# A change to a kernel

A Trainium2 kernel in Tile for eight cores. Each change is traced through the code before it is run; then its result is given, and at the end why.

## The inputs

From the reference program:

~~~python
D_MODEL = 1024
BATCH = 1
SEQ = 1024
DEPTH = 1
HEAD_DIM = 64
D_MIX = D_MODEL
GM_GROUPS = 4
GM_WIDTH = GM_GROUPS * HEAD_DIM
GM_CHUNK = 128
NSA_HEADS = 8
NSA_KV_HEADS = 2
NSA_WIDTH = NSA_HEADS * HEAD_DIM
NSA_KV_WIDTH = NSA_KV_HEADS * HEAD_DIM
CMP_BLOCK = 32
CMP_STRIDE = 16
CMP_HIDDEN = 2 * HEAD_DIM
SLC_BLOCK = 64
N_SLC = 16
WINDOW = 512
Q_BLOCK = 128
N_BRANCH = 3
HG_HEADS = 4
HG_WIDTH = HG_HEADS * HEAD_DIM
HG_CHUNK = 64
N_GROUPS = 4
EXPERTS_PER_GROUP = 4
N_EXPERTS = N_GROUPS * EXPERTS_PER_GROUP
TOP_K = 2
D_EXPERT = 512
IN_SPLITS = (GM_WIDTH, GM_WIDTH, NSA_WIDTH) + (NSA_KV_WIDTH,) * 6 + (N_BRANCH * NSA_HEADS,) + (HG_WIDTH,) * 4
IN_COLS = 2 * GM_WIDTH + NSA_WIDTH + 6 * NSA_KV_WIDTH + N_BRANCH * NSA_HEADS + 4 * HG_WIDTH
DEEPNORM_ALPHA = (2.0 * DEPTH) ** 0.25
DEEPNORM_BETA = (8.0 * DEPTH) ** -0.25
LN_EPS = 1e-5
RMS_EPS = 1e-6
NEG_INF = -1e30
FORCE_SELECT = 1e4
kernel_name = 'hybrid_gmlp_nsa_hgrn2_hmoe_deepnorm'
~~~

The reference program's inputs, by name, type and shape, before any split over the cores:

~~~text
x: bfloat16 [1, 1024, 1024]
w_in: bfloat16 [1, 1024, 2840]
gm_v_gain: bfloat16 [1, 256]
gm_v_bias: bfloat16 [1, 256]
gm_w_s: bfloat16 [1, 4, 128, 128]
gm_b_s: bfloat16 [1, 4, 128]
cmp_pos: bfloat16 [1, 2, 32, 64]
cmp_w1: bfloat16 [1, 2, 2048, 128]
cmp_w2: bfloat16 [1, 2, 128, 64]
nsa_gate_b: bfloat16 [1, 24]
hg_lower: bfloat16 [1, 256]
out_gain: bfloat16 [1, 1024]
w_out: bfloat16 [1, 1024, 1024]
ln1_g: bfloat16 [1, 1024]
ln1_b: bfloat16 [1, 1024]
router_group_w: bfloat16 [1, 1024, 4]
router_group_b: bfloat16 [1, 4]
router_expert_w: bfloat16 [1, 1024, 16]
router_expert_b: bfloat16 [1, 16]
exp_w_gate: bfloat16 [1, 16, 1024, 512]
exp_w_up: bfloat16 [1, 16, 1024, 512]
exp_w_down: bfloat16 [1, 16, 512, 1024]
ln2_g: bfloat16 [1, 1024]
ln2_b: bfloat16 [1, 1024]
~~~

## The kernel

This version passes the check below. Parts that the changes do not touch are left out, as marked.

~~~python
import numpy as np
import ml_dtypes
from concourse import mybir, bass
BF = mybir.dt.bfloat16
F32 = mybir.dt.float32
AF = mybir.ActivationFunctionType
OP = mybir.AluOpType
AX = mybir.AxisListType
G8 = [list(range(8))]
NEG = -1e30
ALPHA = 2.0 ** 0.25
LEVELS = (128, 64, 32, 16, 8, 4, 2)
C_ID, C_PT = 0, 128
C_FL, C_EO = 640, 656
C_CQ, C_CK, C_WQ, C_WK, C_TR, C_CMQ = [672 + 128 * i for i in range(6)]
C_HM = 1440
C_CMK = C_HM + 1024
C_IO = C_CMK + 1024
C_TS, C_ON, C_PR, C_R32, C_T11 = C_IO + 256, C_IO + 384, C_IO + 512, C_IO + 536, C_IO + 568
C_END = C_T11 + 11
Q0, K0, W0, X0, VS0, VW0, G0, SW = 0, 128, 256, 384, 512, 577, 642, 648
NT, NT0 = 11, 8
def _consts():
# ... lines 24 to 49 left out
    t[65, C_PT + W0:C_PT + W0 + 128] = 1
    t[66, C_PT + 384:C_PT + 512] = 1
    t[:, C_FL:C_FL + 8] = 1
    t[:64, C_EO] = 1
    t[64:, C_EO + 1] = 1
    t[:, C_R32:C_R32 + 32] = np.where(np.arange(32) % 8 == 0, 0, 1)[None, :]
    t[:, C_T11:C_T11 + 11] = 128 * np.arange(11)[None, :]
    return t.astype(ml_dtypes.bfloat16)
def input_shard_spec():
    return {}
def kernel(tc, ins, outs):
    nc = tc.nc
    out = outs[0]
    V, A, P, T, S = nc.vector, nc.scalar, nc.gpsimd, nc.tensor, nc.sync
    pid = nc.partition_id()
    grp = pid // 2
    par = pid % 2
    ctab = nc.inline_tensor(_consts(), name="ctab")
    w_in = ins["w_in"][0]
    from contextlib import ExitStack
    es = ExitStack()
    with es:
        const = es.enter_context(tc.sbuf_pool(name="const", bufs=1))
        es1 = ExitStack()
        ph1 = es1.enter_context(tc.sbuf_pool(name="ph1", bufs=1))
        wk = es1.enter_context(tc.sbuf_pool(name="wk", bufs=2))
        psw = es1.enter_context(tc.psum_pool(name="psw", bufs=5))
        pss = es1.enter_context(tc.psum_pool(name="pss", bufs=3))
        def bank():
            return psw.tile([128, 512], F32, name="bank", tag="bank")
        def big():
            return psb.tile([128, 1024], F32, name="big", tag="big")
        def small(shape=(128, 512), dt=F32):
            return pss.tile(list(shape), dt, name="small", tag="small")
        ct = const.tile([128, C_END], BF, name="ct")
        xown = const.tile([128, 1024], BF, name="xown")
        wbig = const.tile([128, 24576], BF, name="wbig")
        chunks = []
        o_ = 0
        for c0, c1 in ((512, 1024), (1024, 1408), (1408, 1816), (1816, 2328), (2328, 2840), (0, 512)):
            chunks.append((c0, c1, wbig[:, o_:o_ + 8 * (c1 - c0)].rearrange("p (k c) -> p k c", k=8)))
            o_ += 8 * (c1 - c0)
        def win(k, a, b):
            for c0, c1, v in chunks:
                if c0 <= a and b <= c1:
                    return v[:, k, a - c0:b - c0]
            raise ValueError((a, b))
        ident = ct[:, C_ID:C_ID + 128]
        def wload(c0, c1, eng=S):
            v = [v for a, b, v in chunks if (a, b) == (c0, c1)][0]
            eng.dma_start(out=v, in_=w_in[:, c0:c1].rearrange("(k p) c -> p k c", p=128))
        S.dma_start(out=xown[:], in_=ins["x"][0][bass.ds(pid * 128, 128), :])
        A.dma_start(out=ct[:, 0:C_CQ], in_=ctab[:, 0:C_CQ])
        wload(512, 1024)
        wload(1024, 1408)
        wload(1408, 1816)
        pos = ph1.tile([32, 128], BF, name="pos")
        S.dma_start(out=pos[:].rearrange("l (w d) -> l w d", w=2), in_=ins["cmp_pos"][0].rearrange("w l d -> l w d"))
        w2 = ph1.tile([128, 2, 64], BF, name="w2")
        S.dma_start(out=w2[:], in_=ins["cmp_w2"][0].rearrange("w h d -> h w d"))
        gb = ph1.tile([128, 3], BF, name="gb")
        S.dma_start(out=gb[:], in_=ins["nsa_gate_b"][0:1, bass.ds(pid * 3, 3)].broadcast_to([128, 3]))
        w1 = ph1.tile([128, 32, 128], BF, name="w1")
# ... lines 113 to 115 left out
        ws = ph1.tile([128, 4, 128], BF, name="ws")
        bs = ph1.tile([128, 4], BF, name="bs")
        gvg = ph1.tile([128, 256], BF, name="gvg")
        gvb = ph1.tile([128, 256], BF, name="gvb")
        gain = ph1.tile([128, 5], BF, name="gain")
        og = ins["out_gain"]
        xTo = ph1.tile([128, 1024], BF, name="xTo")
        ps = small((128, 1024), BF)
        for k in range(8):
            T.transpose(ps[:, k * 128:(k + 1) * 128], xown[:, k * 128:(k + 1) * 128], ident)
        V.tensor_copy(xTo[:], ps[:])
        xt = lambda k: xTo[:, k * 128:(k + 1) * 128]
        snd = ph1.tile([128, 8, SW], BF, name="snd")
        P.tensor_copy(snd[64:128, :, 0:384], ct[64:128, C_PT:C_PT + 384].unsqueeze(1).broadcast_to([64, 8, 384]))
# ... lines 130 to 132 left out
        half = const.tile([128, 32], F32, name="half")
        P.memset(half[:], -0.5)
        kca = ph1.tile([128, 128], BF, name="kca")
        P.memset(kca[0:64, :], 0.0)
        P.tensor_copy(kca[64:128, :], ct[64:128, C_PT + 384:C_PT + 512])
        hh = ph1.tile([128, 2, 64], BF, name="hh")
        P.memset(hh[:], 0.0)
        vca = ph1.tile([128, 65], BF, name="vca")
        P.memset(vca[:], 0.0)
        P.memset(vca[:, 64:65], 1.0)
        rst = ph1.tile([128, 256], F32, name="rst")
        P.memset(rst[:], 1.0)
        P.memset(rst[:].rearrange("p (j t) -> p j t", j=2)[:, :, 0:1], 0.0)
        def rep(ap, n=4):
            return ap.unsqueeze(1).broadcast_to([ap.shape[0], n, ap.shape[1]])
        def a_proj1():
            ps = small()
            for j in range(4):
                for k in range(8):
                    T.matmul(ps[:, j * 128:(j + 1) * 128], lhsT=win(k, 512 + j * 128, 640 + j * 128), rhs=xt(k), start=(k == 0), stop=(k == 7))
            p3 = ps[:].rearrange("p (j t) -> p j t", j=4)
            A.activation(snd[0:64, 0::2, Q0:Q0 + 128], p3[0:64], AF.Copy, scale=0.125)
            V.tensor_scalar(snd[0:64, 1::2, Q0:Q0 + 128], p3[64:128], 0.125, None, OP.mult)
        def a_proj2():
            ps = small()
            for k in range(8):
                T.matmul(ps[:, 256:384], lhsT=win(k, 1280, 1408), rhs=xt(k), start=(k == 0), stop=(k == 7))
# ... lines 160 to 168 left out
        def a_proj3():
            ps = small()
            for k in range(8):
                T.matmul(ps[:, 0:128], lhsT=xt(k), rhs=win(k, 1408, 1536), start=(k == 0), stop=(k == 7))
            for k in range(8):
                T.matmul(ps[:, 128:280], lhsT=xt(k), rhs=win(k, 1664, 1816), start=(k == 0), stop=(k == 7))
            ps2 = small()
            for k in range(8):
                T.matmul(ps2[:, 0:128], lhsT=win(k, 1536, 1664), rhs=xt(k), start=(k == 0), stop=(k == 7))
# ... lines 178 to 180 left out
            V.tensor_copy(snd[:, :, G0:G0 + 3], ps[:, 256:280].rearrange("p (h b) -> p h b", b=3))
            V.tensor_copy(snd[0:64, 0:4, W0:W0 + 128], rep(ps2[0:64, 0:128]))
            A.copy(snd[0:64, 4:8, W0:W0 + 128], rep(ps2[64:128, 0:128]))
        def norm_stats(src, n, eps):
            sq = wk.tile([128, 4, 64], F32, name="sq")
            P.tensor_tensor(sq[:, 0:n], src, src, OP.mult)
            ss = wk.tile([128, 8], F32, name="ss")
            V.tensor_reduce(ss[:, 0:n], sq[:, 0:n], AX.X, OP.add)
            V.tensor_scalar(ss[:, 0:n], ss[:, 0:n], 1.0 / 64, eps, OP.mult, OP.add)
            P.tensor_tensor(ss[:, 0:n], ss[:, 0:n], half[:, 0:n], OP.pow)
            return ss[:, 0:n]
        def bc(ap, n):
            return ap.unsqueeze(2).broadcast_to([128, n, 64])
        q2 = ph1.tile([128, 256], BF, name="q2")
        ff = ph1.tile([128, 256], F32, name="ff")
        hio = ph1.tile([128, 2, 4, 64], BF, name="hio")
        k2 = ph1.tile([128, 256], BF, name="k2")
        bn = ph1.tile([128, 256], F32, name="bn")
        ybl = ph1.tile([128, 2, 4, 64], BF, name="ybl")
        gx = ph1.tile([128, 2, 4, 64], BF, name="gx")
        vpid = nc.vector.partition_id()
        flag = ph1.tile([128, 1], F32, name="flag")
        V.tensor_copy(flag[:], ct[:, bass.ds(vpid % 2 + C_EO, 1)])
        cfl = ph1.tile([128, 8], F32, name="cfl")
        V.tensor_copy(cfl[:], ct[:, bass.ds(C_FL + 8 - vpid, 8)])
        def hg_proj():
            ps = small()
            for j in range(4):
                for k in range(8):
                    T.matmul(ps[:, j * 128:(j + 1) * 128], lhsT=win(k, 1816 + j * 128, 1944 + j * 128), rhs=xt(k), start=(k == 0), stop=(k == 7))
            A.copy(q2[:], ps[:, 0:256])
            V.tensor_copy(ff[:], ps[:, 256:512])
            ps = small()
            for k in range(8):
                T.matmul(ps[:], lhsT=xt(k), rhs=win(k, 2328, 2840), start=(k == 0), stop=(k == 7))
            A.copy(hio[:].rearrange("p a h d -> p (a h d)"), ps[:])
        gxf = ph1.tile([128, 512], F32, name="gxf")
        gxt = ph1.tile([128, 512], F32, name="gxt")
        def gm_a():
            ps = small()
            for k in range(8):
                T.matmul(ps[:], lhsT=xt(k), rhs=win(k, 0, 512), start=(k == 0), stop=(k == 7))
            A.copy(gxf[:], ps[:])
            P.tensor_tensor(gxt[:], gxf[:], gxf[:], OP.mult)
        def gm_b():
            V.tensor_scalar(gxt[:], gxt[:], 0.044715, 1.0, OP.mult, OP.add)
            P.tensor_tensor(gxt[:], gxt[:], gxf[:], OP.mult)
        def gm_c():
            A.activation(gxt[:], gxt[:], AF.Tanh, scale=0.7978845608028654)
            A.mul(gxf[:], gxf[:], 0.5)
        def gm_d():
            V.tensor_copy(gx[0:1, 0, 0, 0:1], kca[0:1, 0:1])
            V.scalar_tensor_tensor(gx[:].rearrange("p a h d -> p (a h d)"), gxt[:], 1.0, gxf[:], OP.add, OP.mult)
            V.tensor_reduce(mu[:], gx[:, 1], AX.X, OP.add)
            V.tensor_scalar(mu[:], mu[:], 1.0 / 64, None, OP.mult)
            P.tensor_tensor(gc[:], gx[:, 1], bc(mu[:], 4), OP.subtract)
        mu = ph1.tile([128, 4], F32, name="mu")
        gc = ph1.tile([128, 4, 64], F32, name="gc")
        gvn = ph1.tile([128, 4, 64], BF, name="gvn")
        yg = ph1.tile([128, 4, 64], F32, name="yg")
        def hg_decay():
            sp = wk.tile([128, 256], F32, name="sp", bufs=1)
            A.activation(sp[:], ff[:], AF.Softplus, scale=-1.0)
            V.tensor_tensor_scan(bn[:], rst[:], sp[:], 0.0, OP.mult, OP.add)
            P.tensor_tensor(sp[:], ff[:], sp[:], OP.add)
            A.activation(k2[:], sp[:], AF.Exp, scale=-1.0)
        wl = [ph1.tile([128, 256], BF, name=f"W{l}") for l in range(7)]
        def hg_level(l):
            B = LEVELS[l]
            nb, h = 256 // B, B // 2
            v3 = lambda ap: ap.rearrange("p (n b) -> p n b", b=B)
            b3 = v3(bn[:, 0:256])
            ref = b3[:, :, h - 1:h].broadcast_to([128, nb, h])
            D3 = v3(wk.tile([128, 256], F32, name="hD")[:])
            P.tensor_tensor(D3[:, :, 0:h], b3[:, :, 0:h], ref, OP.subtract)
            V.tensor_tensor(D3[:, :, h:], ref, b3[:, :, h:], OP.subtract)
            E3 = v3(wk.tile([128, 256], BF, name="hE")[:])
            A.activation(E3, D3, AF.Exp)
            W3 = v3(wl[l][:])
            P.tensor_tensor(W3[:, :, 0:h], E3[:, :, 0:h], v3(k2[:, 0:256])[:, :, 0:h], OP.mult)
            V.tensor_tensor(W3[:, :, h:], E3[:, :, h:], v3(q2[:])[:, :, h:], OP.mult)
        Eq = ph1.tile([128, 256], BF, name="Eq")
        us = ph1.tile([128, 130], F32, name="us")
        b4 = bn[:].rearrange("p (j t) -> p j t", j=2)
        def hg_state_prep():
            Dk = wk.tile([128, 256], F32, name="hD")
            V.tensor_tensor(Dk[:].rearrange("p (j t) -> p j t", j=2), b4, b4[:, :, 127:128].broadcast_to([128, 2, 128]), OP.subtract)
            Ek = wk.tile([128, 256], BF, name="hE")
            A.activation(Ek[:], Dk[:], AF.Exp)
            kd = wk.tile([128, 256], BF, name="kd", bufs=1)
            V.tensor_tensor(kd[:], Ek[:], k2[:], OP.mult)
            A.activation(us[:, 128:130].unsqueeze(2), b4[:, :, 127:128], AF.Exp, scale=-1.0)
            pk = small((128, 1024), BF)
            for j in range(2):
                T.transpose(pk[:, j * 128:(j + 1) * 128], kd[:, j * 128:(j + 1) * 128], ident)
            kdT = wk.tile([128, 256], BF, name="kdT", bufs=1)
            V.tensor_copy(kdT[:], pk[:, 0:256])
            pu = small()
            for h in range(4):
                p_, q_ = h // 2, h % 2
                T.matmul(pu[q_ * 64:q_ * 64 + 64, p_ * 64:p_ * 64 + 64], lhsT=kdT[:, p_ * 128 + q_ * 64:p_ * 128 + q_ * 64 + 64], rhs=hio[:, 0, h, :], start=True, stop=True)
            V.tensor_copy(us[:, 0:128], pu[:, 0:128])
            A.activation(Eq[:], bn[:, 0:256], AF.Exp, scale=-1.0)
            P.tensor_tensor(Eq[:], Eq[:], q2[:], OP.mult)
        hm = ct[:, C_HM:C_HM + 1024]
        yh = ph1.tile([128, 4, 64], F32, name="yh")
        def hg_chunk(h):
            jj, qd = h // 2, h % 2
            r = slice(qd * 64, qd * 64 + 64)
            js = slice(jj * 128, (jj + 1) * 128)
            am = wk.tile([128, 1024], BF, name="am")
            for u in range(2):
                pa = bank()
                for l in range(4 * u, 4 * u + 4):
                    a_, b_ = (wl[l], wl[l]) if l < 7 else (k2, q2)
                    T.matmul(pa[:, (l % 4) * 128:(l % 4 + 1) * 128], lhsT=a_[r, js], rhs=b_[r, js], start=True, stop=True)
                V.tensor_tensor(am[:, u * 512:(u + 1) * 512], pa[:], hm[:, u * 512:(u + 1) * 512], OP.mult)
            po = small()
            for l in range(8):
                T.matmul(po[:, 0:64], lhsT=am[:, l * 128:(l + 1) * 128], rhs=hio[:, 0, h, :], start=(l == 0), stop=(l == 7))
            A.copy(yh[:, h, :], po[:, 0:64])
        a_proj1()
        a_proj2()
        a_proj3()
        posT = ph1.tile([128, 32], BF, name="posT")
        ps = small((128, 1024), BF)
        T.transpose(ps[:, 0:32], pos[:, :], ident[0:32, 0:32])
        V.tensor_copy(posT[:], ps[:, 0:32])
        pbs = ph1.tile([128, 2], F32, name="pbs")
        for w in range(2):
            r = slice(w * 64, (w + 1) * 64)
            pb = small()
            for l in range(32):
                T.matmul(pb[:, 0:1], lhsT=w1[r, l, :], rhs=posT[r, l:l + 1], start=(l == 0), stop=(l == 31))
            V.tensor_copy(pbs[:, w:w + 1], pb[:, 0:1])
        rcva = ph1.tile([128, 8, SW], BF, name="rcva")
        with tc.collective(replica_groups=G8, shared_outs=[rcva[:]], sems=1) as cc_:
            (sem,) = cc_.sems
            inc = cc_.remote_dma_broadcast_einops(rcva[:].bitcast(F32), snd[:].bitcast(F32), remote_sem=sem, rearrange="R p S f -> S p R f")
            cc_.wait_inc(sem, inc, acquire=[rcva[:]])
        def gate(dst, src):
            P.tensor_copy(dst, src)
        r0 = rcva[0:1, 0, X0:X0 + 1]
        sl = snd[0:1, 0, G0:G0 + 1]
# ... lines 325 to 345 left out
        uga = ph1.tile([128, 8, 130], F32, name="uga")
        def u_gather():
            with tc.collective(replica_groups=G8, shared_outs=[uga[:]], sems=1) as cc_:
                (sem,) = cc_.sems
                inc = cc_.remote_dma_broadcast_einops(uga[:], us[:], remote_sem=sem, repeat="R p f -> S p R f")
                cc_.wait_inc(sem, inc, acquire=[uga[:]])
        xg = nc.dram_tensor("xg", [1024, 1024], BF)
        sc = nc.dram_tensor("sc", [1024, 1024], BF)
        zt = const.tile([128, 1024], BF, name="zt")
        P.memset(zt[:], 0.0)
        wo = const.tile([128, 8, 1024], BF, name="wo")
        lnp = const.tile([128, 4, 1024], BF, name="lnp")
        rw = const.tile([128, 8, 20], BF, name="rw")
        rb = const.tile([128, 20], BF, name="rb")
        ewgu = wbig[:, 0:16384].rearrange("p (e k c) -> p e k c", e=4, k=8)
        ewd = wbig[:, 16384:24576].rearrange("p (e m c) -> p e m c", e=4, m=2)
        def late_loads():
            for d_ in (wo[0:1, 0, 0:1], lnp[0:1, 0, 0:1], lnp[0:1, 1, 0:1], lnp[0:1, 2, 0:1], lnp[0:1, 3, 0:1], rw[0:1, 0, 0:1], rw[0:1, 0, 4:5]):
                gate(d_, r0)
            S.dma_start(out=wo[:], in_=ins["w_out"][0].rearrange("(k p) d -> p k d", p=128))
            for i, n in enumerate(("ln1_g", "ln1_b", "ln2_g", "ln2_b")):
                S.dma_start(out=lnp[:, i, :], in_=ins[n][0:1, :].broadcast_to([128, 1024]))
            with nc.allow_non_contiguous_dma(reason="router"):
                S.dma_start(out=rw[:, :, 0:4], in_=ins["router_group_w"][0].rearrange("(k p) c -> p k c", p=128))
                S.dma_start(out=rw[:, :, 4:20], in_=ins["router_expert_w"][0].rearrange("(k p) c -> p k c", p=128))
            S.dma_start(out=rb[:, 0:4], in_=ins["router_group_b"][0:1, :].broadcast_to([128, 4]))
            S.dma_start(out=rb[:, 4:20], in_=ins["router_expert_b"][0:1, :].broadcast_to([128, 16]))
        def zero_sc():
            S.dma_start(out=sc[:].rearrange("(t p) d -> p t d", p=128), in_=zt[:].unsqueeze(1).broadcast_to([128, 8, 1024]))
        def expert_loads():
            for g in range(4):
                for d_ in (ewgu[0:1, g, 0, 0:1], ewgu[0:1, g, 0, 256:257], ewd[0:1, g, 0, 0:1]):
                    gate(d_, r0)
                ex_ = bass.ds(grp + 4 * g, 1)
                hc = bass.ds(par * 256, 256)
                S.dma_start(out=ewgu[:, g, :, 0:256], in_=ins["exp_w_gate"][0][ex_, :, hc].rearrange("e (k p) c -> p (e k) c", p=128))
                S.dma_start(out=ewgu[:, g, :, 256:512], in_=ins["exp_w_up"][0][ex_, :, hc].rearrange("e (k p) c -> p (e k) c", p=128))
                S.dma_start(out=ewd[:, g], in_=ins["exp_w_down"][0][ex_, hc, :].rearrange("e (k p) c -> p (e k) c", p=128))
        late_loads()
        sb = ph1.tile([128, 2, 64], BF, name="sb")
        dm = ph1.tile([128, 8, 2], F32, name="dm")
        om = ph1.tile([128, 8], F32, name="om")
        um = ph1.tile([128, 7, 2, 64], F32, name="um")
        def st_a():
            cb = cfl[:].unsqueeze(2)
            P.tensor_tensor(um[:].rearrange("p c j v -> p c (j v)"), uga[:, 0:7, 0:128], cfl[:, 0:7].unsqueeze(2).broadcast_to([128, 7, 128]), OP.mult)
            V.tensor_scalar(om[:], cfl[:], -1.0, 1.0, OP.mult, OP.add)
            V.tensor_tensor(dm[:], uga[:, :, 128:130], cb.broadcast_to([128, 8, 2]), OP.mult)
            V.tensor_tensor(dm[:], dm[:], om[:].unsqueeze(2).broadcast_to([128, 8, 2]), OP.add)
        def st_b(cs):
            for c in cs:
                for j in range(2):
                    V.scalar_tensor_tensor(um[:, c, j, :], um[:, c - 1, j, :], dm[:, c, j:j + 1], um[:, c, j, :], OP.mult, OP.add)
        def st_c():
            V.tensor_copy(sb[:], um[:, 6])
        ccx = ph1.tile([128, 1024], BF, name="ccx")
        V.tensor_copy(ccx[:].rearrange("p (r t) -> p r t", r=8), rcva[:, :, X0:X0 + 128])
        gt = ph1.tile([128, 8, 3], F32, name="gt")
        V.tensor_tensor(gt[:], rcva[:, :, G0:G0 + 3], gb[:].unsqueeze(1).broadcast_to([128, 8, 3]), OP.add)
        def gelu(dst, x, tmp):
            V.scalar_tensor_tensor(tmp, x, 0.044715, x, OP.mult, OP.mult)
            V.scalar_tensor_tensor(tmp, tmp, 1.0, x, OP.add, OP.mult)
            A.activation(tmp, tmp, AF.Tanh, scale=0.7978845608028654)
            V.scalar_tensor_tensor(dst, tmp, 1.0, x, OP.add, OP.mult)
        def compress(w):
            r = slice(w * 64, (w + 1) * 64)
            ph = small()
            for l in range(32):
                T.matmul(ph[:, 0:63], lhsT=w1[r, l, :], rhs=ccx[r, l:l + 62 * 16 + 1:16], start=(l == 0), stop=(l == 31))
            cx = wk.tile([128, 2, 64], F32, name="cx")
            V.tensor_scalar(cx[:, 0, 0:63], ph[:, 0:63], pbs[:, w:w + 1], None, OP.add)
            gelu(hh[:, w, 0:63], cx[:, 0, 0:63], cx[:, 1, 0:63])
            pc = small()
            if w == 0:
                T.matmul(pc[0:64, 0:63], lhsT=w2[:, 0, :], rhs=hh[:, 0, 0:63], start=True, stop=True)
                V.tensor_scalar(kca[0:64, 0:63], pc[0:64, 0:63], 0.5, None, OP.mult)
            else:
                T.matmul(pc[0:63, 64:128], lhsT=hh[:, 1, 0:63], rhs=w2[:, 1, :], start=True, stop=True)
                V.tensor_scalar(vca[0:63, 0:64], pc[0:63, 64:128], 0.5, None, OP.mult)
        compress(0)
        A.activation(gt[:], gt[:], AF.Tanh, scale=0.5)
        V.tensor_scalar(gt[:], gt[:], 0.5, 0.5, OP.mult, OP.add)
        rv = ph1.tile([128, 1], F32, name="rv")
        P.memset(rv[:], 1.0)
        P.affine_select(out=rv[:], in_=rv[:], pattern=[[0, 1]], compare_op=OP.is_ge, fill=0.0, base=-31, channel_multiplier=1)
        V.tensor_tensor(gt[:, 0, 0:1], gt[:, 0, 0:1], rv[:], OP.mult)
        yT = const.tile([128, 4, 128], BF, name="yT")
        gainf = ph1.tile([128, 5], F32, name="gainf")
        def loc_T(a):
            pt = small((128, 1024), BF)
            for k in range(2):
                T.transpose(pt[:, k * 128:(k + 1) * 128], ybl[:, a].rearrange("p h d -> p (h d)")[:, k * 128:(k + 1) * 128], ident)
            for k in range(2):
                V.tensor_scalar(yT[:, 2 * a + k, :], pt[:, k * 128:(k + 1) * 128], gainf[:, 2 * a + k:2 * a + k + 1], None, OP.mult)
        ssb = ph1.tile([128, 3, 4], F32, name="ssb")
        sqb = ph1.tile([128, 3, 4, 64], F32, name="sqb")
        th = ph1.tile([128, 4, 64], F32, name="th")
        def sq_(i, src):
            P.tensor_tensor(sqb[:, i], src, src, OP.mult)
        def ms_(i, eps):
            V.tensor_reduce(ssb[:, i], sqb[:, i], AX.X, OP.add)
            V.tensor_scalar(ssb[:, i], ssb[:, i], 1.0 / 64, eps, OP.mult, OP.add)
            P.tensor_tensor(ssb[:, i], ssb[:, i], half[:, 0:4], OP.pow)
        def ho_a():
            for q_ in range(2):
                r = slice(q_ * 64, q_ * 64 + 64)
                pi = small()
                for j in range(2):
                    T.matmul(pi[:, j * 64:(j + 1) * 64], lhsT=Eq[r, j * 128:(j + 1) * 128], rhs=sb[r, j, :], start=True, stop=True)
                V.tensor_tensor(yh[:, q_::2, :], yh[:, q_::2, :], pi[:, 0:128].rearrange("p (j d) -> p j d", j=2), OP.add)
            sq_(0, yh[:])
        def ho_b():
            A.activation(th[:], hio[:, 1], AF.Tanh, scale=0.5)
            V.scalar_tensor_tensor(th[:], th[:], 1.0, hio[:, 1], OP.add, OP.mult)
        def ho_c():
            V.tensor_scalar(ssb[:, 0], ssb[:, 0], 0.5, None, OP.mult)
            V.tensor_tensor(yh[:], yh[:], bc(ssb[:, 0], 4), OP.mult)
            V.tensor_tensor(ybl[:, 1], yh[:], th[:], OP.mult)
        wsT = ph1.tile([128, 4, 128], BF, name="wsT")
        def gm_w():
            pw = small((128, 1024), BF)
            for g in range(4):
                T.transpose(pw[:, g * 128:(g + 1) * 128], ws[:, g, :], ident)
            V.tensor_tensor(wsT[:], pw[:, 0:512].rearrange("p (g t) -> p g t", g=4), ct[:, C_TR:C_TR + 128].unsqueeze(1).broadcast_to([128, 4, 128]), OP.mult)
        def gm_e():
            V.tensor_tensor(gvn[:], gc[:], bc(ssb[:, 1], 4), OP.mult)
            P.tensor_tensor(gvn[:], gvn[:], gvg[:].rearrange("p (g d) -> p g d", g=4), OP.mult)
            P.tensor_tensor(gvn[:], gvn[:], gvb[:].rearrange("p (g d) -> p g d", g=4), OP.add)
        def gm_f():
            pz = small()
            for g in range(4):
                T.matmul(pz[:, g * 64:(g + 1) * 64], lhsT=wsT[:, g, :], rhs=gvn[:, g, :], start=True, stop=True)
            V.tensor_tensor(yg[:], pz[:, 0:256].rearrange("p (g d) -> p g d", g=4), bs[:].unsqueeze(2).broadcast_to([128, 4, 64]), OP.add)
            P.tensor_tensor(yg[:], yg[:], gx[:, 0], OP.mult)
        def gm_g():
            V.tensor_tensor(ybl[:, 0], yg[:], bc(ssb[:, 2], 4), OP.mult)
        ycat = ph1.tile([128, 8, 65], F32, name="ycat")
        P.memset(ycat[:, :, 64:65], 8e-3)
        ybf = ph1.tile([128, 8, 128], BF, name="ybf")
        sq8 = ph1.tile([128, 8], F32, name="sq8")
        q_ = lambda c: rcva[:, c, Q0:Q0 + 128]
        kk = lambda o, a, b: rcva[:, a:b, o:o + 128]
        n3 = lambda ap: ap.rearrange("p (n k) -> p n k", k=128)
        def s_piece(blocks, c):
            ps = bank()
            i = 0
            while i < len(blocks):
                o, k, m = blocks[i]
                n = 1
                if m is None:
                    while i + n < len(blocks) and blocks[i + n] == (o, k + n, None):
                        n += 1
                d_ = ps[:, i * 128:(i + n) * 128]
                T.matmul(n3(d_), lhsT=q_(c), rhs=kk(o, k, k + n), start=True, stop=(m is None))
                if m is not None:
                    T.matmul(d_, lhsT=ident, rhs=ct[:, m:m + 128], start=False, stop=True)
                i += n
            return ps
        def att_max(c):
            lo = max(0, c - 4)
            slc = [(K0, k, None if k < c else C_CQ) for k in range(c + 1)]
            wn = [(W0, k, C_CQ if k == c else (C_WQ if c >= 4 and k == lo else None)) for k in range(lo, c + 1)]
            mx = wk.tile([128, 2, 2], F32, name="mx")
            mb = wk.tile([128, 3], BF, name="mb")
            for b_, bl in enumerate((slc, wn)):
                for i in range(0, len(bl), 4):
                    pcs = bl[i:i + 4]
                    ps = s_piece(pcs, c)
                    V.tensor_reduce(mx[:, i // 4, b_:b_ + 1] if c >= 4 else mb[:, b_:b_ + 1], ps[:, 0:len(pcs) * 128], AX.X, OP.max)
            ps = bank()
            T.matmul(ps[:, 0:63], lhsT=q_(c), rhs=kca[:, 0:63], start=True, stop=False)
            T.matmul(ps[:, 0:63], lhsT=ident, rhs=ct[:, C_CMQ + 56 - 8 * c:C_CMQ + 56 - 8 * c + 63], start=False, stop=True)
            V.tensor_reduce(mb[:, 2:3], ps[:, 0:63], AX.X, OP.max)
            if c >= 4:
                V.tensor_tensor(mb[:, 0:2], mx[:, 0, :], mx[:, 1, :], OP.max)
            pm = small()
            T.matmul(pm[64:67, 0:128], lhsT=mb[:], rhs=ident, start=True, stop=True)
            A.mul(rcva[64:67, c, Q0:Q0 + 128], pm[64:67, 0:128], -1.0)
        def att_exp(c):
            lo = max(0, c - 4)
            p1 = wk.tile([128, 1024], BF, name="p1")
            p2 = wk.tile([128, 768], BF, name="p2")
            slc = [(rcva[:, k, K0:K0 + 128], C_CK if k == c else None) for k in range(c + 1)]
            wn = [(kca[:], C_CMK + c * 128)] + [(rcva[:, k, W0:W0 + 128], C_CK if k == c else (C_WK if c >= 4 and k == lo else None)) for k in range(lo, c + 1)]
            for pp, bl in ((p1, slc), (p2, wn)):
                for i in range(0, len(bl), 4):
                    pcs = bl[i:i + 4]
                    ps = bank()
                    for n, (ap, m) in enumerate(pcs):
                        d_ = ps[:, n * 128:(n + 1) * 128]
                        T.matmul(d_, lhsT=ap, rhs=q_(c), start=True, stop=(m is None))
                        if m is not None:
                            T.matmul(d_, lhsT=ident, rhs=ct[:, m:m + 128], start=False, stop=True)
                    A.activation(pp[:, i * 128:(i + len(pcs)) * 128], ps[:, 0:len(pcs) * 128], AF.Exp)
            return p1, p2
        def att_out(c, p1, p2):
            lo = max(0, c - 4)
            nk = c - lo
            o = small()
            T.matmul(o[:, 0:65], lhsT=p2[:, 0:128], rhs=vca[:], start=True, stop=True)
            for k in range(c + 1):
                T.matmul(o[:, 65:130], lhsT=p1[:, k * 128:(k + 1) * 128], rhs=rcva[:, k, VS0:VS0 + 65], start=(k == 0), stop=(k == c))
            for i in range(nk + 1):
                T.matmul(o[:, 130:195], lhsT=p2[:, (i + 1) * 128:(i + 2) * 128], rhs=rcva[:, lo + i, VW0:VW0 + 65], start=(i == 0), stop=(i == nk))
            o3 = o[:, 0:195].rearrange("p (b d) -> p b d", b=3)
            cf = wk.tile([128, 3], F32, name="cf")
            V.reciprocal(cf[:].unsqueeze(2), o3[:, :, 64:65])
            V.tensor_tensor(cf[:], cf[:], gt[:, c, :], OP.mult)
            A.activation(ycat[:, c, 0:64], o3[:, 0, 0:64], AF.Copy, scale=cf[:, 0:1])
            V.scalar_tensor_tensor(ycat[:, c, 0:64], o3[:, 1, 0:64], cf[:, 1:2], ycat[:, c, 0:64], OP.mult, OP.add)
            V.scalar_tensor_tensor(ycat[:, c, 0:64], o3[:, 2, 0:64], cf[:, 2:3], ycat[:, c, 0:64], OP.mult, OP.add)
            jk = wk.tile([128, 65], F32, name="jk")
            A.activation(jk[:], ycat[:, c, :], AF.Square, scale=0.125, accum_out=sq8[:, c:c + 1])
        def att_rs(c):
            P.tensor_tensor(sq8[:, c:c + 1], sq8[:, c:c + 1], half[:, 0:1], OP.pow)
        def att_fin(c):
            V.tensor_scalar(ybf[:, c, :].rearrange("p (a d) -> p a d", a=2), ycat[:, c, 0:64].unsqueeze(1).broadcast_to([128, 2, 64]), sq8[:, c:c + 1], None, OP.mult)
        snd2 = ph1.tile([128, 8, 128], BF, name="snd2")
        rcv = const.tile([128, 8, 128], BF, name="rcv")
        gfl = ph1.tile([128, 1], F32, name="gfl")
        def att_T(cs):
            pt = small((128, 1024), BF)
            for c in cs:
                T.transpose(pt[:, c * 128:(c + 1) * 128], ybf[:, c, :], ident)
            c0, c1 = min(cs), max(cs) + 1
            V.tensor_scalar(snd2[:, c0:c1, :], pt[:, c0 * 128:c1 * 128].rearrange("p (s t) -> p s t", t=128), gfl[:], None, OP.mult)
        att_max(7)
        att_max(6)
        compress(1)
        order = [7, 6, 5, 4, 3, 2, 1, 0]
        def gains():
            V.tensor_copy(gainf[:], gain[:])
            V.tensor_tensor(gfl[:], gainf[:, 4:5], flag[:], OP.mult)
        side = [hg_proj, hg_decay, hg_state_prep, u_gather] + [lambda l=l: hg_level(l) for l in range(7)] + [lambda: hg_chunk(0), lambda: hg_chunk(1), gm_a, expert_loads, lambda: hg_chunk(2), gm_b, lambda: hg_chunk(3), gm_c,
                gains, st_a, gm_d, gm_w, lambda: st_b((1, 2, 3)), lambda: sq_(1, gc[:]), lambda: st_b((4, 5, 6)), st_c, lambda: ms_(1, 1e-5), ho_a, gm_e,
                lambda: ms_(0, 1e-6), ho_b, gm_f, ho_c, lambda: sq_(2, yg[:]), lambda: loc_T(1), lambda: ms_(2, 1e-6), gm_g, lambda: loc_T(0)]
        def step(n=2):
            for _ in range(n):
                if side:
                    side.pop(0)()
        pend = None
        outs_ = []
        for n, c in enumerate(order):
            pp_ = att_exp(c)
            step()
            if n + 2 < 8:
                att_max(order[n + 2])
            step()
            if pend is not None:
                att_out(*pend)
                outs_.append(pend[0])
            if len(outs_) > 1:
                att_rs(outs_[-2])
            step()
            if len(outs_) > 2:
                att_fin(outs_[-3])
            if n == 6:
                att_T((7, 6, 5, 4))
            pend = (c, *pp_)
        att_out(*pend)
        att_rs(1)
        att_rs(0)
        step(len(side))
        for c in (2, 1, 0):
            att_fin(c)
        att_T((3, 2, 1, 0))
        py = [bank(), bank()]
        for n in range(2):
            for j, k in enumerate((0, 1, 6, 7)):
                T.matmul(py[n][:], lhsT=yT[:, j, :], rhs=wo[:, k, n * 512:(n + 1) * 512], start=(j == 0), stop=False)
        with tc.collective(replica_groups=G8, shared_outs=[rcv[:]], sems=1) as cc_:
            (sem,) = cc_.sems
            inc = cc_.remote_dma_broadcast_einops(rcv[:], snd2[:], remote_sem=sem, rearrange="R p S f -> S p R f")
            cc_.wait_inc(sem, inc, acquire=[rcv[:]])
        rs2 = const.tile([128, 4, 128], BF, name="rs2")
        z1 = const.tile([128, 1024], F32, name="z1")
        st1 = const.tile([128, 2, 6], F32, name="st1")
        V.tensor_tensor(rs2[:], rcv[:, 0::2, :], rcv[:, 1::2, :], OP.add)
        for n in range(2):
            hs = slice(n * 512, (n + 1) * 512)
            for j in range(4):
                T.matmul(py[n][:], lhsT=rs2[:, j, :], rhs=wo[:, 2 + j, hs], start=False, stop=(j == 3))
            V.scalar_tensor_tensor(z1[:, hs], xown[:, hs], ALPHA, py[n][:], OP.mult, OP.add)
            V.bn_stats(st1[:, n, :], z1[:, hs])
        es1.close()
        psb = es.enter_context(tc.psum_pool(name="psb", bufs=3))
        pss = es.enter_context(tc.psum_pool(name="pss2", bufs=2))
        ph2 = es.enter_context(tc.sbuf_pool(name="ph2", bufs=1, reuse_waits="tile"))
        wk2 = es.enter_context(tc.sbuf_pool(name="wk2", bufs=2))
        def rstd(st):
            ag = ph2.tile([128, 2], F32, name=f"ag_{st.tensor.name}")
            V.bn_aggr(ag[:], st.rearrange("p a b -> p (a b)"))
            r_ = ph2.tile([128, 1], F32, name=f"r_{st.tensor.name}")
            V.tensor_scalar(r_[:], ag[:, 1:2], 1e-5, None, OP.add)
            P.tensor_tensor(r_[:], r_[:], half[:, 0:1], OP.pow)
            return ag[:, 0:1], r_[:]
        x1 = ph2.tile([128, 1024], F32, name="x1")
        m_, r_ = m1_, r1 = rstd(st1[:])
        x1b = ph2.tile([128, 1024], BF, name="x1b")
# ... lines 645 to 650 left out
        ga = ph2.tile([128, 8, 16], F32, name="ga")
        with tc.collective(replica_groups=G8, shared_outs=[xg[:], ga[:]], sems=2) as cc_:
            sem, sem2 = cc_.sems
            inc = cc_.remote_dma_broadcast_einops(xg[:], x1b[:], remote_sem=sem, repeat="R p f -> S (R p) f")
            pt2 = small((128, 1024), BF)
            for k in range(8):
                T.transpose(pt2[:, k * 128:(k + 1) * 128], x1b[:, k * 128:(k + 1) * 128], ident)
            x1T = ph2.tile([128, 1024], BF, name="x1T")
            V.tensor_copy(x1T[:], pt2[:])
            pl = small()
            for k in range(8):
                T.matmul(pl[:, 0:20], lhsT=x1T[:, k * 128:(k + 1) * 128], rhs=rw[:, k, :], start=(k == 0), stop=(k == 7))
            lg = ph2.tile([128, 20], F32, name="lg")
            V.tensor_tensor(lg[:], pl[:, 0:20], rb[:], OP.add)
            gm = ph2.tile([128, 8], F32, name="gm")
            oh = ph2.tile([128, 4], F32, name="oh")
            V.tensor_reduce(gm[:, 0:1], lg[:, 0:4], AX.X, OP.max)
            V.tensor_scalar(oh[:], lg[:, 0:4], gm[:, 0:1], None, OP.is_equal)
            ex = ph2.tile([128, 4], F32, name="ex")
# ... lines 670 to 672 left out
            t4 = ph2.tile([128, 4, 4], F32, name="t4")
            V.tensor_tensor(t4[:], lg[:, 4:20].rearrange("p (g j) -> p g j", g=4), oh[:].unsqueeze(2).broadcast_to([128, 4, 4]), OP.mult)
            le = ph2.tile([128, 4], F32, name="le")
            V.tensor_reduce(le[:], t4[:].rearrange("p g j -> p j g"), AX.X, OP.add)
            m1 = ph2.tile([128, 4], F32, name="m1")
            m2 = ph2.tile([128, 4], F32, name="m2")
            le2 = ph2.tile([128, 4], F32, name="le2")
# ... lines 680 to 692 left out
            gate = ph2.tile([128, 4, 4], F32, name="gate")
# ... lines 694 to 698 left out
        gsel = ph2.tile([128, 4, 8], F32, name="gsel")
        V.tensor_copy(gsel[:].unsqueeze(3), ga[:].rearrange("p r (g j) -> p g r j", j=4)[:, :, :, bass.ds(vgrp, 1)])
        sel = ph2.tile([128, 32], BF, name="sel")
        V.tensor_scalar(sel[:], gsel[:].rearrange("p g r -> p (g r)"), 0.0, None, OP.is_gt)
        pcn = small()
        T.matmul(pcn[:, 0:32], lhsT=ct[:, C_TS:C_TS + 128], rhs=sel[:], start=True, stop=True)
        T.matmul(pcn[:, 32:64], lhsT=ct[:, C_ON:C_ON + 128], rhs=sel[:], start=True, stop=True)
        vals = ph2.tile([128, 8, 5], BF, name="vals")
        P.tensor_copy(vals[:, :, 0:3], ct[:, C_PR:C_PR + 24].rearrange("p (r c) -> p r c", c=3))
        gtk = ph2.tile([128, 8], F32, name="gtk")
# ... lines 709 to 711 left out
        inc_ = ph2.tile([128, 32], F32, name="inc_")
        V.tensor_tensor_scan(inc_[:], ct[:, C_R32:C_R32 + 32], pcn[:, 32:64], 0.0, OP.mult, OP.add)
        cnt = inc_[:].rearrange("p (g r) -> p g r", r=8)[:, :, 7:8].rearrange("p g o -> p (g o)")
        t4b = ph2.tile([128, 4], mybir.dt.int32, name="t4b")
        V.tensor_scalar(t4b[:], cnt, 127.0, None, OP.add)
        V.tensor_scalar(t4b[:], t4b[:], 127, None, OP.bitwise_and)
        w4 = ph2.tile([128, 4], F32, name="w4")
        V.scalar_tensor_tensor(w4[:], cnt, 127.0, t4b[:], OP.add, OP.subtract)
        e4 = ph2.tile([128, 4], F32, name="e4")
        V.tensor_tensor_scan(e4[:], ct[:, C_ON:C_ON + 4], w4[:], 0.0, OP.mult, OP.add)
        b4_ = ph2.tile([128, 4], F32, name="b4_")
        V.tensor_tensor(b4_[:], e4[:], w4[:], OP.subtract)
        eid = ph2.tile([128, NT], mybir.dt.int32, name="eid")
        eif = ph2.tile([128, NT], F32, name="eif")
# ... lines 726 to 729 left out
        ntl = ph2.tile([128, 1], mybir.dt.int32, name="ntl")
        V.tensor_copy(ntl[:], e4[:, 3:4])
        pos_ = ph2.tile([128, 32], F32, name="pos_")
# ... lines 733 to 736 left out
        p8 = ph2.tile([128, 8], F32, name="p8")
        V.tensor_reduce(p8[:], pos_[:].rearrange("p (g r) -> p r g", r=8), AX.X, OP.add)
        lowi = ph2.tile([128, 8], mybir.dt.int32, name="lowi")
        low = ph2.tile([128, 8], F32, name="low")
# ... lines 741 to 744 left out
        toh = ph2.tile([128, 8, NT], BF, name="toh")
        V.tensor_tensor(toh[:], p8[:].unsqueeze(2).broadcast_to([128, 8, NT]), io11.unsqueeze(1).broadcast_to([128, 8, NT]), OP.is_equal)
        wv = ph2.tile([128, 8, 5, NT], BF, name="wv")
        V.tensor_tensor(wv[:], toh[:].unsqueeze(2).broadcast_to([128, 8, 5, NT]), vals[:].unsqueeze(3).broadcast_to([128, 8, 5, NT]), OP.mult)
        oneh = ph2.tile([128, 8, 128], BF, name="oneh")
        pix = small()
        for r in range(8):
            V.tensor_scalar(oneh[:, r, :], ct[:, C_IO:C_IO + 128], low[:, r:r + 1], None, OP.is_equal)
            T.matmul(pix[:, 0:5 * NT], lhsT=oneh[:, r, :], rhs=wv[:, r].rearrange("p v i -> p (v i)"), start=(r == 0), stop=(r == 7))
        vls = ph2.tile([128, 5, NT], F32, name="vls")
        V.tensor_copy(vls[:].rearrange("p a b -> p (a b)"), pix[:, 0:5 * NT])
        idg = ph2.tile([128, NT], mybir.dt.int32, name="idg")
        V.scalar_tensor_tensor(idg[:], vls[:, 1, :], 128.0, vls[:, 0, :], OP.mult, OP.add)
        V.tensor_scalar(vls[:, 2, :], vls[:, 2, :], -4096.0, 4096.0, OP.mult, OP.add)
        ids = ph2.tile([128, NT], mybir.dt.int32, name="ids")
        V.tensor_tensor(ids[:], vls[:, 2, :], idg[:], OP.add)
        gsl = ph2.tile([128, NT], F32, name="gsl")
        V.tensor_tensor(gsl[:], vls[:, 3, :], vls[:, 4, :], OP.add)
        V.tensor_scalar(gsl[:], gsl[:], 0.5, None, OP.mult)
        _, ev = nc.values_load_multi_w_load_instructions(eid[0:1, 0:NT], engines=[mybir.EngineType.PE], min_val=0, max_val=3)
        xs = ph2.tile([128, NT0, 1024], BF, name="xs")
        scat = []
        def m_gather(i):
            P.indirect_dma_start(out=xs[:, i % NT0, :], out_offset=None, in_=xg[:], in_offset=bass.IndirectOffsetOnAxis(ap=idg[:, i:i + 1], axis=0))
        def m_tr(i):
            pp = small((128, 1024), BF)
            for k in range(8):
                T.transpose(pp[:, k * 128:(k + 1) * 128], xs[:, i % NT0, k * 128:(k + 1) * 128], ident)
            xT = wk2.tile([128, 1024], BF, name="xT", bufs=3)
            V.tensor_copy(xT[:], pp[:])
            return xT
        def m_up(i, xT):
            pg = big()
            for k in range(8):
                T.matmul(pg[:, 0:512], lhsT=xT[:, k * 128:(k + 1) * 128], rhs=wbig[:, 0:16384].rearrange("p (e kc) -> p e kc", e=4)[:, bass.ds(ev[i], 1), k * 512:(k + 1) * 512].rearrange("p e c -> p (e c)"), start=(k == 0), stop=(k == 7))
            th_ = wk2.tile([128, 256], F32, name="th_")
            A.activation(th_[:], pg[:, 0:256], AF.Tanh, scale=0.5)
            V.scalar_tensor_tensor(th_[:], th_[:], 1.0, pg[:, 0:256], OP.add, OP.mult)
            hb = wk2.tile([128, 256], BF, name="hb")
            V.scalar_tensor_tensor(hb[:], pg[:, 256:512], gsl[:, i:i + 1], th_[:], OP.mult, OP.mult)
            return hb
        def m_down(i, hb):
            ph_ = small((128, 1024), BF)
            for m in range(2):
                T.transpose(ph_[:, m * 128:(m + 1) * 128], hb[:, m * 128:(m + 1) * 128], ident)
            hT = wk2.tile([128, 256], BF, name="hT")
# ... lines 791 to 796 left out
            ysl = wk2.tile([128, 1024], BF, name="ysl", bufs=3)
# ... lines 798 to 803 left out
        def m_tiles(ts):
# ... lines 805 to 812 left out
            for n_, i in enumerate(ts):
                if n_ + 1 < len(ts):
                    xTs[ts[n_ + 1]] = m_tr(ts[n_ + 1])
                hbs[i] = m_up(i, xTs.pop(i))
                if n_:
                    m_down(ts[n_ - 1], hbs.pop(ts[n_ - 1]))
            m_down(ts[-1], hbs.pop(ts[-1]))
        m_tiles(list(range(NT0)))
        nv = nc.values_load(ntl[0:1, 0:1], min_val=0, max_val=128 * NT)
        with tc.If(nv > 128 * NT0):
            scat.clear()
            m_tiles(list(range(NT0, NT)))
        for n in range(2):
            hs = slice(n * 512, (n + 1) * 512)
            V.scalar_tensor_tensor(x1[:, hs], z1[:, hs], r1, lnp[:, 1, hs], OP.mult, OP.add)
        yr = ph2.tile([128, 8, 1024], BF, name="yr")
# ... lines 829 to 833 left out
        z2 = ph2.tile([128, 1024], F32, name="z2")
        st2 = ph2.tile([128, 2, 6], F32, name="st2")
# ... lines 836 to 842 left out
        yfin = ph2.tile([128, 1024], BF, name="yfin")
# ... lines 844 to 856 left out
~~~

## The check

Each version is built for the chip and then run in the instruction-level simulator with its race detector on. The run must end, and the outputs must be finite and agree with the reference within bounds. A version can fail by a data race, a semaphore race, a deadlock, NaN or inf, wrong values, a read of memory that it has not written, or a refusal by the build. The simulator fills memory that was never written with NaN and refuses most reads of bytes that still belong to an earlier tile. Tile gives a tile its slot at its first write; tiles of one tag take their slots in the order in which the code first writes them, while other ready work may be reordered; a deadlock over slots is found when the kernel is built.

## Change 1, to the kernel above

~~~diff
--- before.py
+++ after.py
@@ -73,8 +73,11 @@
         es1 = ExitStack()
         ph1 = es1.enter_context(tc.sbuf_pool(name="ph1", bufs=1))
         wk = es1.enter_context(tc.sbuf_pool(name="wk", bufs=2))
-        psw = es1.enter_context(tc.psum_pool(name="psw", bufs=5))
-        pss = es1.enter_context(tc.psum_pool(name="pss", bufs=3))
+        psw = es1.enter_context(tc.psum_pool(name="psw", bufs=4))
+        pss = es1.enter_context(tc.psum_pool(name="pss", bufs=2))
+        psf = es1.enter_context(tc.psum_pool(name="psf", bufs=2))
+        def fill(shape=(128, 512), dt=F32):
+            return psf.tile(list(shape), dt, name="fill", tag="fill")
         def bank():
             return psw.tile([128, 512], F32, name="bank", tag="bank")
         def big():
@@ -204,20 +207,20 @@
         cfl = ph1.tile([128, 8], F32, name="cfl")
         V.tensor_copy(cfl[:], ct[:, bass.ds(C_FL + 8 - vpid, 8)])
         def hg_proj():
-            ps = small()
+            ps = fill()
             for j in range(4):
                 for k in range(8):
                     T.matmul(ps[:, j * 128:(j + 1) * 128], lhsT=win(k, 1816 + j * 128, 1944 + j * 128), rhs=xt(k), start=(k == 0), stop=(k == 7))
             A.copy(q2[:], ps[:, 0:256])
             V.tensor_copy(ff[:], ps[:, 256:512])
-            ps = small()
+            ps = fill()
             for k in range(8):
                 T.matmul(ps[:], lhsT=xt(k), rhs=win(k, 2328, 2840), start=(k == 0), stop=(k == 7))
             A.copy(hio[:].rearrange("p a h d -> p (a h d)"), ps[:])
         gxf = ph1.tile([128, 512], F32, name="gxf")
         gxt = ph1.tile([128, 512], F32, name="gxt")
         def gm_a():
-            ps = small()
+            ps = fill()
             for k in range(8):
                 T.matmul(ps[:], lhsT=xt(k), rhs=win(k, 0, 512), start=(k == 0), stop=(k == 7))
             A.copy(gxf[:], ps[:])
@@ -270,12 +273,12 @@
             kd = wk.tile([128, 256], BF, name="kd", bufs=1)
             V.tensor_tensor(kd[:], Ek[:], k2[:], OP.mult)
             A.activation(us[:, 128:130].unsqueeze(2), b4[:, :, 127:128], AF.Exp, scale=-1.0)
-            pk = small((128, 1024), BF)
+            pk = fill((128, 1024), BF)
             for j in range(2):
                 T.transpose(pk[:, j * 128:(j + 1) * 128], kd[:, j * 128:(j + 1) * 128], ident)
             kdT = wk.tile([128, 256], BF, name="kdT", bufs=1)
             V.tensor_copy(kdT[:], pk[:, 0:256])
-            pu = small()
+            pu = fill()
             for h in range(4):
                 p_, q_ = h // 2, h % 2
                 T.matmul(pu[q_ * 64:q_ * 64 + 64, p_ * 64:p_ * 64 + 64], lhsT=kdT[:, p_ * 128 + q_ * 64:p_ * 128 + q_ * 64 + 64], rhs=hio[:, 0, h, :], start=True, stop=True)
@@ -290,12 +293,12 @@
             js = slice(jj * 128, (jj + 1) * 128)
             am = wk.tile([128, 1024], BF, name="am")
             for u in range(2):
-                pa = bank()
+                pa = fill()
                 for l in range(4 * u, 4 * u + 4):
                     a_, b_ = (wl[l], wl[l]) if l < 7 else (k2, q2)
                     T.matmul(pa[:, (l % 4) * 128:(l % 4 + 1) * 128], lhsT=a_[r, js], rhs=b_[r, js], start=True, stop=True)
                 V.tensor_tensor(am[:, u * 512:(u + 1) * 512], pa[:], hm[:, u * 512:(u + 1) * 512], OP.mult)
-            po = small()
+            po = fill()
             for l in range(8):
                 T.matmul(po[:, 0:64], lhsT=am[:, l * 128:(l + 1) * 128], rhs=hio[:, 0, h, :], start=(l == 0), stop=(l == 7))
             A.copy(yh[:, h, :], po[:, 0:64])
@@ -432,7 +435,7 @@
         yT = const.tile([128, 4, 128], BF, name="yT")
         gainf = ph1.tile([128, 5], F32, name="gainf")
         def loc_T(a):
-            pt = small((128, 1024), BF)
+            pt = fill((128, 1024), BF)
             for k in range(2):
                 T.transpose(pt[:, k * 128:(k + 1) * 128], ybl[:, a].rearrange("p h d -> p (h d)")[:, k * 128:(k + 1) * 128], ident)
             for k in range(2):
@@ -449,7 +452,7 @@
         def ho_a():
             for q_ in range(2):
                 r = slice(q_ * 64, q_ * 64 + 64)
-                pi = small()
+                pi = fill()
                 for j in range(2):
                     T.matmul(pi[:, j * 64:(j + 1) * 64], lhsT=Eq[r, j * 128:(j + 1) * 128], rhs=sb[r, j, :], start=True, stop=True)
                 V.tensor_tensor(yh[:, q_::2, :], yh[:, q_::2, :], pi[:, 0:128].rearrange("p (j d) -> p j d", j=2), OP.add)
@@ -463,7 +466,7 @@
             V.tensor_tensor(ybl[:, 1], yh[:], th[:], OP.mult)
         wsT = ph1.tile([128, 4, 128], BF, name="wsT")
         def gm_w():
-            pw = small((128, 1024), BF)
+            pw = fill((128, 1024), BF)
             for g in range(4):
                 T.transpose(pw[:, g * 128:(g + 1) * 128], ws[:, g, :], ident)
             V.tensor_tensor(wsT[:], pw[:, 0:512].rearrange("p (g t) -> p g t", g=4), ct[:, C_TR:C_TR + 128].unsqueeze(1).broadcast_to([128, 4, 128]), OP.mult)
@@ -472,7 +475,7 @@
             P.tensor_tensor(gvn[:], gvn[:], gvg[:].rearrange("p (g d) -> p g d", g=4), OP.mult)
             P.tensor_tensor(gvn[:], gvn[:], gvb[:].rearrange("p (g d) -> p g d", g=4), OP.add)
         def gm_f():
-            pz = small()
+            pz = fill()
             for g in range(4):
                 T.matmul(pz[:, g * 64:(g + 1) * 64], lhsT=wsT[:, g, :], rhs=gvn[:, g, :], start=True, stop=True)
             V.tensor_tensor(yg[:], pz[:, 0:256].rearrange("p (g d) -> p g d", g=4), bs[:].unsqueeze(2).broadcast_to([128, 4, 64]), OP.add)
@@ -571,32 +574,27 @@
             V.tensor_scalar(snd2[:, c0:c1, :], pt[:, c0 * 128:c1 * 128].rearrange("p (s t) -> p s t", t=128), gfl[:], None, OP.mult)
         att_max(7)
         att_max(6)
-        compress(1)
         order = [7, 6, 5, 4, 3, 2, 1, 0]
         def gains():
             V.tensor_copy(gainf[:], gain[:])
             V.tensor_tensor(gfl[:], gainf[:, 4:5], flag[:], OP.mult)
         side = [hg_proj, hg_decay, hg_state_prep, u_gather] + [lambda l=l: hg_level(l) for l in range(7)] + [lambda: hg_chunk(0), lambda: hg_chunk(1), gm_a, expert_loads, lambda: hg_chunk(2), gm_b, lambda: hg_chunk(3), gm_c,
-                gains, st_a, gm_d, gm_w, lambda: st_b((1, 2, 3)), lambda: sq_(1, gc[:]), lambda: st_b((4, 5, 6)), st_c, lambda: ms_(1, 1e-5), ho_a, gm_e,
+                st_a, gm_d, gm_w, lambda: st_b((1, 2, 3)), lambda: sq_(1, gc[:]), lambda: st_b((4, 5, 6)), st_c, lambda: ms_(1, 1e-5), ho_a, gm_e,
                 lambda: ms_(0, 1e-6), ho_b, gm_f, ho_c, lambda: sq_(2, yg[:]), lambda: loc_T(1), lambda: ms_(2, 1e-6), gm_g, lambda: loc_T(0)]
-        def step(n=2):
-            for _ in range(n):
-                if side:
-                    side.pop(0)()
         pend = None
+        gains()
         outs_ = []
         for n, c in enumerate(order):
             pp_ = att_exp(c)
-            step()
             if n + 2 < 8:
                 att_max(order[n + 2])
-            step()
+            if n == 1:
+                compress(1)
             if pend is not None:
                 att_out(*pend)
                 outs_.append(pend[0])
             if len(outs_) > 1:
                 att_rs(outs_[-2])
-            step()
             if len(outs_) > 2:
                 att_fin(outs_[-3])
             if n == 6:
@@ -605,10 +603,11 @@
         att_out(*pend)
         att_rs(1)
         att_rs(0)
-        step(len(side))
         for c in (2, 1, 0):
             att_fin(c)
         att_T((3, 2, 1, 0))
+        for f_ in side:
+            f_()
         py = [bank(), bank()]
         for n in range(2):
             for j, k in enumerate((0, 1, 6, 7)):
~~~

### Trace

1. Hunks in order.
 - Pools: `psw` 5→4, `pss` 3→2, new `psf` with `bufs=2`, helper `fill()`, tag `fill`.
 - `hg_proj`, `gm_a`: three tiles go from `small` to `fill`.
 - `hg_state_prep`: `pk`, `pu` to `fill`.
 - `hg_chunk`: `pa` from `bank` to `fill`, `po` from `small` to `fill`.
 - `loc_T`, `ho_a`, `gm_w`, `gm_f`: `pt`, `pi`, `pw`, `pz` to `fill`.
 - Schedule: `compress(1)` moves to trip n=1; `gains` leaves `side` and runs before the loop; `step` and its calls go.
 - Tail: all of `side` runs after `att_T((3, 2, 1, 0))` and before `py`.

2. PSUM space. `bank` is 512 × 4 = 2048 bytes, one bank. `fill((128, 1024), BF)` is 1024 × 2 = 2048 bytes, also one bank. The sum is 4 + 2 + 2 = 8, and PSUM has 8 banks per partition. After `es1.close()` come `psb` at 3 × 2 and `pss2` at 2, again 8, unchanged. It fits exactly. SBUF gains no tile.

3. Can two `small` slots starve the front of the kernel? `a_proj3` holds two at once: `ps` is filled, then `ps2 = small()` is written before the printed copies of `ps`. That is exactly two. Earlier tiles (`xTo` transposes, `a_proj1`) are copied out by A and V without needing a later `small`. `ps2`'s slot comes free when an earlier tile's copies finish, and those depend on nothing later. The middle of `a_proj2` and three lines of `a_proj3` are left out; the printed parts show one and two tiles. `posT` holds one. The `pbs` loop takes one `pb` per trip, read at once.

4. `small` inside attention. `att_max` writes `pm`, then `A.mul(rcva[64:67, ...], pm...)` reads it. `compress` writes `ph`, reads it into `cx`, and only then writes `pc`, whose source `hh` derives from `ph`. `att_out` writes `o` and reads it into `cf` and `ycat`. At n=1 the order is `pm` (c=5), `ph`, `pc`, `o` (c=7). With two slots, `ph`, `pc` and `o` each need a slot that an earlier tile has released. Each release depends on earlier code only, so no cycle arises. `att_T` at n=6 holds one.

5. `bank` with four slots. Each `s_piece` tile is read by one reduce and each `att_exp` tile by one activation before the next is asked for in the code. Then `py` takes two and keeps them through the exchange. Could something after `py` want a bank? `side` has already run, and its banks are now `fill`. Nothing before `es1.close()` asks again.

6. `fill` with two slots. `hg_proj`: slot 0 for the q/f tile, slot 1 for the 512 columns; the readers are `A.copy`, `V.tensor_copy`, `A.copy`. `pk` takes slot 0 after `q2` and `ff` are copied, and `pu` takes slot 1 after `hio` is copied. `pu` needs `kdT`, read from `pk`, which occupies the other slot. First `hg_chunk`: `pa` u=0 slot 0, `pa` u=1 slot 1, `po` slot 0. `po` needs `am`, whose first half frees slot 0 and whose second half comes from slot 1; neither multiply waits for `po`. Chunk 1 then starts in slot 1, already read. The last one, `loc_T(0)`, holds one tile read by two `tensor_scalar` calls. No cycle.

7. Are bytes of a `fill` slot read unwritten, or accumulated onto leftovers? `pu`: h=0..3 cover partition halves 0:64 and 64:128 and columns 0:64 and 64:128, matching `pu[:, 0:128]`. `po` starts with `start=(l == 0)`, and 0:64 is read. `pi` writes 0:128 and 0:128 is read. `pw` covers 0:512. `pz` covers 0:256. Every group opens with `start=True`; the Trainium skill says that clears the written bits of the bank's touched quadrants and overwrites, so an earlier tenant cannot leak in. Groups sharing a tile run one after another, so no open sum is cleared. Transposes still go to BF tiles.

8. Who writes `gfl` before `att_T((7, 6, 5, 4))`? `gains()` now runs before trip 0 and writes `gainf` from `gain`, then `gfl` from `gainf[:, 4:5]` and `flag`, written above. The load of `gain` is not printed, but it precedes the loop either way since `side` contains no load of it. `loc_T` finds `gainf` written.

9. Is `vca` ready for `att_out`? `pend` is None at n=0. At n=1 the order is `att_exp(6)`, `att_max(5)`, `compress(1)`, `att_out(7, ...)`. The write `V.tensor_scalar(vca[0:63, 0:64], ...)` precedes the matmul with `rhs=vca[:]` in the code, so the dependency is tracked. This is the sharpest moved write, and it lands one line early enough. `p1`/`p2` with two bufs: trip 2 allocates the third after `att_out(7)`.

10. Finishing order. At n=6 `outs_` gains 2, with `att_rs(3)`, `att_fin(4)`, then `att_T` of 7..4: `att_fin(7)` ran at n=3, 6 at n=4, 5 at n=5, 4 at n=6. At n=7 `att_fin(3)` runs; 2, 1, 0 follow the loop. All eight columns of `ybf` exist.

11. Does attention read anything `side` makes? `att_*` use `rcva`, `kca`, `vca`, `gt`, `ct`, `half`, `gfl`: none but the last comes from it. The reverse consumer, `yT` in the `py` matmuls, comes after the `for f_ in side` loop, which ends with `loc_T(0)`.

12. Inside `side` the order holds: `u_gather` after `hg_state_prep`, before `st_a`; `expert_loads` after `hg_proj` and `gm_a`, so the overlaid `wbig` weights have been read, with tracked write-after-read edges. Expert weights are read only in `m_up`. The closure name `gate` is still the function there; it is rebound to a tile much later. No call of `step` survives in the printed lines.

13. Collectives. `u_gather` still follows the `rcva` exchange and precedes the `rcv` one, identically on all eight cores, each with its own `sems=1`. `us` is fully written first: 0:128 from `pu`, 128:130 from the activation. `st_a` reads `uga` after `acquire`. No semaphore is shared anew.

14. Weighing: no fault was reached. The riskiest new access is `att_out(7)` reading `vca`, closed by `if n == 1: compress(1)` just above it; next is the pair held in `a_proj3`, which two slots cover. The remaining risk is unseen `small` use in the omitted lines. The forecast is a pass, with the work more serial.

Verdict before the run: it passes the check (chance of passing: 90 in 100).

### Result

The version passed the check.

## Why change 1 passed

A near version read memory that it had not written, or went out of bounds:

~~~text
concourse.bass_interp.WorkerFailure: Worker process crashed during simulation: 1 (exit code 1), 2 (exit code 1), 3 (exit code 1), 4 (exit code 1), 5 (exit code 1), 6 (exit code 1), 7 (exit code 1), 8 (exit code 1)
Worker 1 raised RuntimeError: Attempt to read data for sbuf tensor gfl_502 (id: 78) accessed memory that's uninitialized
(The other workers' errors are in this exception's `raised`, and on stderr.)
~~~

From that version to this one:

~~~diff
--- before.py
+++ after.py
@@ -580,7 +580,8 @@
             V.tensor_tensor(gfl[:], gainf[:, 4:5], flag[:], OP.mult)
         side = [hg_proj, hg_decay, hg_state_prep, u_gather] + [lambda l=l: hg_level(l) for l in range(7)] + [lambda: hg_chunk(0), lambda: hg_chunk(1), gm_a, expert_loads, lambda: hg_chunk(2), gm_b, lambda: hg_chunk(3), gm_c,
-                gains, st_a, gm_d, gm_w, lambda: st_b((1, 2, 3)), lambda: sq_(1, gc[:]), lambda: st_b((4, 5, 6)), st_c, lambda: ms_(1, 1e-5), ho_a, gm_e,
+                st_a, gm_d, gm_w, lambda: st_b((1, 2, 3)), lambda: sq_(1, gc[:]), lambda: st_b((4, 5, 6)), st_c, lambda: ms_(1, 1e-5), ho_a, gm_e,
                 lambda: ms_(0, 1e-6), ho_b, gm_f, ho_c, lambda: sq_(2, yg[:]), lambda: loc_T(1), lambda: ms_(2, 1e-6), gm_g, lambda: loc_T(0)]
         pend = None
+        gains()
         outs_ = []
         for n, c in enumerate(order):
~~~

The easiest place to break was `gfl`. `att_T` reads it in `V.tensor_scalar(snd2[:, c0:c1, :], ..., gfl[:], None, OP.mult)`, and its only printed writer is `gains`. In the kernel before the change, `gains` was the 20th entry of `side`. Each trip up to then popped six entries, so it ran in trip 3, before the first `att_T((7, 6, 5, 4))` at n=6.

The change runs all of `side` only after `att_T((3, 2, 1, 0))`. With `gains` still in the list, both `att_T` calls would come before the write. The near version is exactly that, and its message says a read of `gfl_502` "accessed memory that's uninitialized". The message does not name the reader; it is likely the `tensor_scalar` in the first `att_T`.

The passing version takes `gains` out of the list and calls `gains()` ahead of the loop, after the `gain` tile and the `flag` write. The rule, that a read needs an earlier write, comes from the check and the message.

The PSUM change holds too: 4 + 2 + 2 = 8 one-bank slots, and the printed code never needs a third live `fill` or `small` tile. `compress(1)` still writes `vca` before `att_out(7, ...)` reads it.

On a chip. No chip run of this version is shown, and a pass in the simulator leaves that open.

The trace in hindsight. The forecast was right. Step 8 decided it: `gains()` writes `gfl` before any `att_T`.

False details: step 4, "`pm` (c=5)" at n=1, and step 9, "`att_max(5)`": `order[3]` is 4, so both are c=4; c=5 belongs to n=0. Step 11, "none but the last comes from it": `gains` left `side`, so none of the seven comes from it. Step 12, "read only in `m_up`": the printed `m_up` takes `wbig[:, 0:16384]`, and `ewd` at 16384:24576 lies outside it; its reader is not printed. Step 3, "The middle of `a_proj2`": the lines left out there run up to `def a_proj3`, so they are the rest of `a_proj2`, the readers of its printed tile included.

Step 14 ranked `vca` as riskiest and missed the run's lesson about `gfl`. Steps 3 and 8 leaned on left-out lines; the result settles the `small` doubt for the build and simulator only.

To carry over. When interleaved side work is moved behind a main loop, list each tile the loop reads that a moved function used to write, and check that its writer now runs before the first reader.
